# A change to a kernel

A Trainium2 kernel in raw Bass for eight cores. Each change is traced through the code before it is run; then its result is given, and at the end why.

## The inputs

From the reference program:

~~~python
D_MODEL = 1024
BATCH = 8
SEQ = 2048
DEPTH = 1
DEC_BATCH = 128
DEC_SEQ = 8
PAST_LEN = 16384
MIX_WIDTH = D_MODEL
A_WIDTH = MIX_WIDTH // 2
B_WIDTH = MIX_WIDTH - A_WIDTH
H_A = 4
DK_A = A_WIDTH // H_A
DV_A = A_WIDTH // H_A
H_B = 4
DK_B = B_WIDTH // H_B
DV_B = B_WIDTH // H_B
IN_WIDTH = 4 * A_WIDTH + 4 * B_WIDTH
D_FF = 2816
CONV_W = 3
CHUNK = 64
ROPE_BASE = 10000.0
EPS = 1e-6
F32 = jnp.float32
def setup_inputs(seed: int = 0) -> dict:
    key = jax.random.key(seed)
    ks = jax.random.split(key, 20)
    nrm = jax.random.normal
    return {
        "x_prompt": nrm(ks[0], (BATCH, SEQ, D_MODEL), F32),
        "x_sample": nrm(ks[1], (DEC_BATCH, DEC_SEQ, D_MODEL), F32),
        "state_hgrn": 0.3 * nrm(ks[2], (DEPTH, DEC_BATCH, H_A, DK_A, DV_A), F32),
        "state_ret": 0.3 * nrm(ks[3], (DEPTH, DEC_BATCH, H_B, DK_B, DV_B), F32),
        "state_conv": nrm(ks[4], (DEPTH, DEC_BATCH, CONV_W - 1, 2 * D_FF), F32),
        "w_norm1": 1.0 + 0.02 * nrm(ks[5], (DEPTH, D_MODEL), F32),
        "w_in": nrm(ks[6], (DEPTH, D_MODEL, IN_WIDTH), F32) * D_MODEL ** -0.5,
        "hgrn_lb": 0.1 * nrm(ks[7], (DEPTH + 1, A_WIDTH), F32),
        "hgrn_norm_w": 1.0 + 0.02 * nrm(ks[8], (DEPTH, DV_A), F32),
        "ret_norm_w": 1.0 + 0.02 * nrm(ks[9], (DEPTH, DV_B), F32),
        "w_out": nrm(ks[10], (DEPTH, MIX_WIDTH, D_MODEL), F32) * MIX_WIDTH ** -0.5,
        "w_norm2": 1.0 + 0.02 * nrm(ks[11], (DEPTH, D_MODEL), F32),
        "w_ffn_in": nrm(ks[12], (DEPTH, D_MODEL, 2 * D_FF), F32) * D_MODEL ** -0.5,
        "conv_w": nrm(ks[13], (DEPTH, CONV_W, 2 * D_FF), F32) * CONV_W ** -0.5,
        "conv_b": 0.02 * nrm(ks[14], (DEPTH, 2 * D_FF), F32),
        "w_ffn_out": nrm(ks[15], (DEPTH, D_FF, D_MODEL), F32) * D_FF ** -0.5,
        "w_norm_f": 1.0 + 0.02 * nrm(ks[16], (D_MODEL,), F32),
    }
~~~

## The kernel

This version passes the check below. Parts that the changes do not touch are left out, as marked.

~~~python
import contextlib
import numpy as np
import ml_dtypes
import concourse.bass as bass
import concourse.mybir as mybir
from concourse.bass_utils import run_bass_kernel_spmd
F32 = mybir.dt.float32
BF16 = mybir.dt.bfloat16
AF = mybir.ActivationFunctionType
ALU = mybir.AluOpType
AX = mybir.AxisListType
EPS = 1e-6
NT = 17
DFF = 2816
PAST_LEN = 16384
GAM = [1.0 - 2.0 ** (-5 - h) for h in range(4)]
FA, QA, RQ, RK, VA, VB, GA, GB = range(8)
WIN_COLS = [512, 0, 2048, 2560, 1024, 3072, 1536, 3584]
class Mem:
    def __init__(self, nc, base=16640, limit=229312):
        self.nc, self.off, self.limit, self.n = nc, base, limit, 0
    def alloc(self, name, shape, dtype):
        off = (self.off + 31) // 32 * 32
        self.n += 1
        t = self.nc.alloc_sbuf_tensor_at("%s_%d" % (name, self.n), list(shape), dtype, offset=off)
        self.off = off + int(np.prod(shape[1:])) * mybir.dt.size(dtype)
        assert self.off <= self.limit, (name, self.off, self.limit)
        return t
class Own:
    def __init__(self, sem):
        self.sem, self.n = sem, 0
    def mark(self, ins):
        ins.then_inc(self.sem, 1)
        self.n += 1
        return self.n
def build_program():
    nc = bass.Bass("TRN2", target_bir_lowering=False)
    def din(name, shape, dt=F32):
        return nc.dram_tensor(name, list(shape), dt, kind="ExternalInput").ap()
    def dout(name, shape, dt=F32):
        return nc.dram_tensor(name, list(shape), dt, kind="ExternalOutput").ap()
# ... lines 42 to 61 left out
    x1_d = nc.dram_tensor("x1s", [NT, 128, 1024], F32).ap()
    h2_d = nc.dram_tensor("h2s", [16, 128, 1024], BF16).ap()
    mem = Mem(nc)
    x1_off = mem.off + 4096
    X = [mem.alloc("X", [128, 1024], F32) for _ in range(4)]
# ... lines 67 to 74 left out
    E = [mem.alloc("E", [128, 8], F32) for _ in range(2)]
    ES = mem.alloc("ES", [128, 4, 16], F32)
# ... lines 77 to 80 left out
    S = nc.alloc_sbuf_tensor_at("S", [128, 8, 128], F32, offset=s_off)
# ... lines 82 to 167 left out
    PS = nc.alloc_psum_tensor("ps", [128, 4096], F32)
    PSb16 = PS[:].bitcast(BF16)
    def bank(i):
        return PS[:, i * 512:(i + 1) * 512]
    def quarter(i, h):
        return PS[:, i * 512 + h * 128:i * 512 + (h + 1) * 128]
    def bankb(i):
        return PSb16[:, i * 1024:(i + 1) * 1024]
    def eighthb(i, k):
        return PSb16[:, i * 1024 + k * 128:i * 1024 + (k + 1) * 128]
    def heads(ap, n=4):
        return ap.rearrange("p (h d) -> p h d", h=n)
    def over(ap, n):
        return ap.rearrange("p (h o) -> p h o", o=1).broadcast_to([128, n, 128])
    def rows(ap, n):
        return ap.rearrange("p (o d) -> p o d", o=1).broadcast_to([128, n, 128])
# ... lines 184 to 188 left out
    def tile_of(i):
        return 16 if i == 0 else i - 1
    def pos(k):
        return 0 if k == 16 else k + 1
    def par(i):
        return 1 if i == 0 else 0
    def gset(i):
        return 2 if i == 0 else (i - 1) % 2
    def xslot(k):
        return (17 if k == 16 else k + 1) % 4
    UNITS = {i: [i - 1] for i in range(1, 17)}
    STEP = {u: i for i in UNITS for u in UNITS[i]}
    def units(i):
        return UNITS[i] if i in UNITS else []
    def units_thru(i):
        return sum(len(UNITS[j]) for j in UNITS if j <= i)
    def first(i):
        return i if i < 3 else 0
    def t1bank(i):
        return (S0, S1, O1)[i] if i < 3 else S0
    def fbank(i):
        return (A, B, C)[i] if i < 3 else A
    def qbank(i):
        return (D, O0, O1)[i] if i < 3 else D
    def rqbank(i):
        return (A, C, O0)[i] if i < 3 else B
    def vabank(i):
        return (S0, S1)[i] if i < 2 else A
    def vbbank(i):
        return (S0, S1)[i] if i < 2 else B
    def gabank(i):
        return (C, D)[i] if i < 2 else C
    def gbbank(i):
        return (O0, O1)[i] if i < 2 else A
    def kTbank(i):
        return B if i < 2 else D
    def qkbank(i):
        return A if i < 2 else B
    def ogbank(k):
        return O1
    def sample_ft(st_, c):
        n = 22 * (st_ - 1) + c
        return 2 * (n // 3) + n % 3 if n >= 0 and n % 3 < 2 else -1
    def sample_pair(st_, c):
        n = 22 * (st_ - 1) + c
        return n // 3 if n >= 0 and n % 3 == 2 else -1
    DOWN = [[0, 1, 2, 3], [4, 5, 6, 7], [8, 9, 10, 11], [12, 16, 13, 14, 15]]
    DORD = [n for tl in DOWN for n in tl]
    XS2 = (2, 3, 0)
    with contextlib.ExitStack() as stack:
        def sem(name):
            return stack.enter_context(nc.semaphore(name))
        l_small, l_tab, l_convw, l_cbf, l_idf = sem("l_small"), sem("l_tab"), sem("l_convw"), sem("l_cbf"), sem("l_idf")
        l_x = [sem("l_x%d" % i) for i in range(4)]
        l_rope = [sem("l_rope%d" % i) for i in range(3)]
        l_win = [sem("l_win%d" % i) for i in range(8)]
        l_wout, l_wnf = sem("l_wout"), sem("l_wnf")
        l_wfi = [sem("l_wfi%d" % i) for i in range(10)]
        l_wfo = [sem("l_wfo%d" % i) for i in range(3)]
        l_sin, o_sin = [sem("l_sin%d" % i) for i in range(2)], [sem("o_sin%d" % i) for i in range(2)]
        l_sc, o_sc = [sem("l_sc%d" % i) for i in range(2)], [sem("o_sc%d" % i) for i in range(2)]
        o_x1 = [sem("o_x1_%d" % i) for i in range(4)]
        o_h2, l_h2, o_s, o_nc = sem("o_h2"), sem("l_h2"), sem("o_s"), sem("o_nc")
        l_r = [sem("l_r%d" % i) for i in range(3)]
        o_y = [sem("o_y%d" % i) for i in range(3)]
        own_a, own_d, own_p = sem("own_a"), sem("own_d"), sem("own_p")
        p_init, d_cst, a_cst = sem("p_init"), sem("d_cst"), sem("a_cst")
        a_sq, p_rs, a_xn, t_xn, d_hT = sem("a_sq"), sem("p_rs"), sem("a_xn"), sem("t_xn"), sem("d_hT")
        t_f, t_q, t_rk, t_va, t_vb, t_ga, t_gb = (sem("t_f"), sem("t_q"), sem("t_rk"), sem("t_va"), sem("t_vb"),
                                                  sem("t_ga"), sem("t_gb"))
        a_th, a_ff, a_kk, d_qT, d_kT, d_rope, p_rp = (sem("a_th"), sem("a_ff"), sem("a_kk"), sem("d_qT"), sem("d_kT"),
                                                      sem("d_rope"), sem("p_rp"))
        t_kT, t_qk, a_ktok, a_qk = sem("t_kT"), sem("t_qk"), sem("a_ktok"), sem("a_qk")
        a_va, a_vb, a_ga, a_gb = sem("a_va"), sem("a_vb"), sem("a_ga"), sem("a_gb")
        t_rq, t_q32, d_q32 = sem("t_rq"), sem("t_q32"), sem("d_q32")
        t_sc, d_scm = sem("t_sc"), sem("d_scm")
        t_o, t_u, d_S, p_S, p_Sb = sem("t_o"), sem("t_u"), sem("d_S"), sem("p_S"), sem("p_Sb")
        a_osq, d_mv, p_mv, p_nm, a_on, d_og = (sem("a_osq"), sem("d_mv"), sem("p_mv"), sem("p_nm"), sem("a_on"),
                                               sem("d_og"))
        t_og, a_ogT, t_y, d_x1 = sem("t_og"), sem("a_ogT"), sem("t_y"), sem("d_x1")
        a_sq2, p_rs2, a_xn2, t_xn2, d_h2 = sem("a_sq2"), sem("p_rs2"), sem("a_xn2"), sem("t_xn2"), sem("d_h2")
        a_sinb, d_qz, d_vb, t_so, a_so, t_us, d_us, p_sn, a_sn = (
            sem("a_sinb"), sem("d_qz"), sem("d_vb"), sem("t_so"), sem("a_so"), sem("t_us"), sem("d_us"), sem("p_sn"),
            sem("a_sn"))
        t_up, a_cv, a_cy, d_cv, p_cv, a_sgl, p_act = (sem("t_up"), sem("a_cv"), sem("a_cy"), sem("d_cv"), sem("p_cv"),
                                                      sem("a_sgl"), sem("p_act"))
        t_us2, p_ext, a_ext, a_cvs, d_cvs, p_nc, a_sgs, d_acs = (sem("t_us2"), sem("p_ext"), sem("a_ext"), sem("a_cvs"),
                                                                 sem("d_cvs"), sem("p_nc"), sem("a_sgs"), sem("d_acs"))
        t_dn, d_dn, a_ysq, p_yrs, d_y = sem("t_dn"), sem("d_dn"), sem("a_ysq"), sem("p_yrs"), sem("d_y")
        block = stack.enter_context(nc.Block())
        def sync(e):
            def load_x(i):
                e.dma_start(out=X[i % 4][:], in_=x_d[tile_of(i % 17) * 128:tile_of(i % 17) * 128 + 128, :]
                            ).then_inc(l_x[i % 4], 16)
            def load_rope(i):
                e.dma_start(out=rope[i % 3][:].rearrange("p a c -> p (a c)"), in_=rope_d[tile_of(i)]
                            ).then_inc(l_rope[i % 3], 16)
            def load_sin(u):
                if u >= 2:
                    e.wait_ge(o_sin[u % 2], 16 * (u // 2))
                c = 1024 * (u % 2)
                e.dma_start(out=Sin[u % 2][:].rearrange("p j v -> p (j v)"), in_=ss_d[u // 2, :, c:c + 1024]
                            ).then_inc(l_sin[u % 2], 16)
            def store_sin(u):
                c = 1024 * (u % 2)
                if u < 8:
                    e.wait_ge(p_sn, u + 1)
                else:
                    e.wait_ge(a_sn, u - 7)
                e.dma_start(out=nss_d[u // 2, :, c:c + 1024], in_=Sin[u % 2][:].rearrange("p j v -> p (j v)")
                            ).then_inc(o_sin[u % 2], 16)
            n_x1 = [0] * 4
            def store_x1(k):
                e.wait_ge(d_x1, k + 1)
                e.dma_start(out=x1_d[k], in_=X[xslot(k)][:]).then_inc(o_x1[xslot(k)], 16)
                n_x1[xslot(k)] += 1
            def store_h2(k):
                if 4 <= k < 16:
                    e.wait_ge(d_h2, k + 1)
                    e.dma_start(out=h2_d[k], in_=h2st[:].rearrange("p k t -> p (k t)")).then_inc(o_h2, 16)
            load_x(0)
            e.dma_start(out=small[:], in_=small_d).then_inc(l_small, 16)
            e.dma_start(out=cbf[:], in_=cbf_d).then_inc(l_cbf, 16)
            load_x(1)
            load_x(2)
            e.dma_start(out=tab[:], in_=tab_d).then_inc(l_tab, 16)
            for i in range(3):
                load_rope(i)
            load_sin(0)
            load_sin(1)
            e.dma_start(out=idf[:], in_=idf_d).then_inc(l_idf, 16)
            load_x(3)
            e.dma_start(out=convw[:], in_=convw_d).then_inc(l_convw, 16)
            e.wait_ge(d_rope, 1)
            load_rope(3)
            for i in range(2, 17):
                k1 = i - 3
                if k1 >= 0:
                    store_x1(k1)
                for u in units(i - 1):
                    store_sin(u)
                if i + 2 <= 17:
                    if k1 >= 0:
                        e.wait_ge(a_xn2, k1 + 1)
                        e.wait_ge(o_x1[xslot(k1)], 16 * n_x1[xslot(k1)])
                    else:
                        e.wait_ge(a_xn, 1)
                    load_x(i + 2)
                if i + 2 <= 16:
                    e.wait_ge(d_rope, i)
                    load_rope(i + 2)
                for u in units(i - 1):
                    if u + 2 <= 15:
                        load_sin(u + 2)
                if k1 >= 0:
                    store_h2(k1)
            store_x1(14)
            for u in units(16):
                store_sin(u)
            store_h2(14)
            e.wait_ge(p_S, 16)
            for h in range(8):
                e.dma_start(out=nhp_d[h] if h < 4 else nrp_d[h - 4], in_=S[:, h, :]).then_inc(o_s, 16)
            store_x1(15)
            store_h2(15)
            store_x1(16)
            e.wait_ge(o_s, 16 * 8)
            e.dma_start(out=wnf[:], in_=wnf_d).then_inc(l_wnf, 16)
            def load_sc(q):
                if q >= 2:
                    e.wait_ge(o_sc[q % 2], 16 * (q // 2))
                e.dma_start(out=scR[q % 2][:].rearrange("p f r -> p (f r)"), in_=sc_d[:, q * 128:(q + 1) * 128]
                            ).then_inc(l_sc[q % 2], 16)
            def store_sc(q):
                e.wait_ge(p_nc, 4 * (q + 1))
                e.dma_start(out=ncs_d[:, q * 128:(q + 1) * 128], in_=scR[q % 2][:].rearrange("p f r -> p (f r)")
                            ).then_inc(o_sc[q % 2], 16)
            e.wait_ge(a_xn2, 17)
            e.wait_ge(o_x1[1], 16 * 5)
            load_sc(0)
            load_sc(1)
            def load_r(r):
                if r < 3:
                    k = 13 + r
                    e.wait_ge(a_xn2, k + 1)
                    e.wait_ge(o_x1[XS2[r]], 16 * n_x1[XS2[r]])
                else:
                    e.wait_ge(o_y[r % 3], 16 * (r // 3))
                n = DORD[r]
                e.wait_ge(o_x1[xslot(n)], 16 * n_x1[xslot(n)])
                e.dma_start(out=X[XS2[r % 3]][:], in_=x1_d[n]).then_inc(l_r[r % 3], 16)
            for r in range(3):
                load_r(r)
            r = 0
            for s in range(4):
                for q in ((), range(3), range(3, 7), range(7, 11))[s]:
                    store_sc(q)
                    if q + 2 < 11:
                        load_sc(q + 2)
                if s < 3:
                    e.wait_ge(t_up, 44 * (s + 1))
                    e.wait_ge(o_h2, 16 * 12)
                    e.dma_start(out=h2T[:].rearrange("p n k t -> p n (k t)"),
                                in_=h2_d[4 * s + 4:4 * s + 8].rearrange("n p f -> p n f")).then_inc(l_h2, 16)
                if s == 3:
                    e.wait_ge(a_cy, 176)
                    e.dma_start(out=ncp_d, in_=carry[:, 0].rearrange("p f r -> p (f r)")).then_inc(o_nc, 16)
                for n in DOWN[s]:
                    e.wait_ge(d_y, r + 1)
                    e.dma_start(out=y_d[n * 128:(n + 1) * 128, :], in_=X[XS2[r % 3]][:]).then_inc(o_y[r % 3], 16)
                    if r + 3 < NT:
                        load_r(r + 3)
                    r += 1
            for i in range(2):
                e.wait_ge(o_sin[i], 16 * 8)
                e.wait_ge(o_sc[i], 16 * (6 - i))
            for i in range(3):
                e.wait_ge(o_y[i], 16 * ((NT - i + 2) // 3))
            e.wait_ge(o_nc, 16)
        def pool(e):
            own = Own(own_p)
            def load_win(m):
                e.dma_start(out=Win[:, m].rearrange("p k n -> p (k n)"), in_=w_in_d[m], max_dma_last_dim=8192
                            ).then_inc(l_win[m], 16)
            def load_wfi(m):
                e.dma_start(out=Wfi[:, 2 * m:2 * m + 2].rearrange("p c k a f -> p c (k a f)"),
                            in_=w_fi_d[:, 2 * m + 2:2 * m + 4], max_dma_last_dim=8192).then_inc(l_wfi[m + 1], 16)
            def load_wfo(j, ca, cb):
                e.dma_start(out=Wfo[:, ca:cb], in_=w_fo_d[:, ca:cb], max_dma_last_dim=8192).then_inc(l_wfo[j], 16)
            def rs0(i):
                e.wait_ge(a_sq, i + 1)
                k = own.mark(e.tensor_scalar(out=cst[:, 16 + i:17 + i], in0=cst[:, 13 + i:14 + i], scalar1=1.0 / 1024, scalar2=EPS,
                                             op0=ALU.mult, op1=ALU.add))
                e.wait_ge(own_p, k)
                e.tensor_tensor(out=cst[:, 19 + i:20 + i], in0=cst[:, 16 + i:17 + i], in1=mhalf, op=ALU.pow).then_inc(p_rs, 1)
            load_win(FA)
            load_win(QA)
            e.memset(zeros[:], 0.0)
            k = own.mark(e.memset(cst[:, 12:13], -0.5))
            e.wait_ge(own_p, k)
            load_win(RQ)
            load_win(RK)
            rs0(0)
            load_win(VA)
            rs0(1)
            load_win(VB)
            rs0(2)
            load_win(GA)
            load_win(GB)
            e.memset(S[:].rearrange("p h v -> p (h v)"), 0.0)
            for h in range(4):
                e.memset(E[0][:, 4 + h:5 + h], float(GAM[h] ** 128))
                e.memset(E[1][:, 4 + h:5 + h], float(GAM[h] ** 128))
            e.memset(qz[0][:], 0.0)
            e.memset(qz[1][:], 0.0).then_inc(p_init, 1)
            e.dma_start(out=Wout[:].rearrange("p k n -> p (k n)"), in_=w_out_d, max_dma_last_dim=8192).then_inc(l_wout, 16)
            def rsx(i):
                e.wait_ge(a_sq, i + 1)
                k = own.mark(e.tensor_scalar(out=st[:, 1:2], in0=st[:, 0:1], scalar1=1.0 / 1024, scalar2=EPS, op0=ALU.mult,
                                             op1=ALU.add))
                e.wait_ge(own_p, k)
                e.tensor_tensor(out=st[:, 2:3], in0=st[:, 1:2], in1=mhalf, op=ALU.pow).then_inc(p_rs, 1)
            def rs2(k_):
                e.wait_ge(a_sq2, k_ + 1)
                k = own.mark(e.tensor_scalar(out=st[:, 5:6], in0=st[:, 4:5], scalar1=1.0 / 1024, scalar2=EPS, op0=ALU.mult,
                                             op1=ALU.add))
                e.wait_ge(own_p, k)
                e.tensor_tensor(out=st[:, 6:7], in0=st[:, 5:6], in1=mhalf, op=ALU.pow).then_inc(p_rs2, 1)
            def rp(i):
                e.wait_ge(d_rope, i + 1)
                if i >= 1:
                    e.wait_ge(t_qk, i)
                if i >= 2:
                    e.wait_ge(t_u, i - 1)
                e.tensor_tensor(out=qtok[:], in0=rt[0][:, 0:4], in1=rt[1][:, 0:4], op=ALU.add)
                e.tensor_tensor(out=ktok[par(i)][:, 4:8], in0=rt[0][:, 4:8], in1=rt[1][:, 4:8], op=ALU.add).then_inc(p_rp, 1)
            def mvp(k):
                m = mv[k % 2]
                e.wait_ge(d_mv, k + 1)
                e.tensor_tensor(out=m[:, 32:40], in0=m[:, 24:32], in1=mhalf.broadcast_to([128, 8]), op=ALU.pow).then_inc(p_mv, 1)
                e.wait_ge(p_mv, k + 1)
                e.tensor_tensor(out=m[:, 40:44], in0=m[:, 4:8], in1=m[:, 36:40], op=ALU.mult).then_inc(p_nm, 1)
            def Ssc(k):
                e.wait_ge(d_S, k + 1)
                e.tensor_tensor(out=S[:], in0=S[:], in1=over(E[k % 2][:], 8), op=ALU.mult).then_inc(p_S, 1)
                if k < 15:
                    e.wait_ge(p_S, k + 1)
                    e.wait_ge(t_o, k + 1)
                    e.tensor_copy(out=Sb[:], in_=S[:]).then_inc(p_Sb, 1)
            def esc(u):
                h, j = u // 2, 8 * (u % 2)
                if h < 4:
                    e.wait_ge(d_us, u + 1)
                    e.tensor_tensor(out=Sin[u % 2][:], in0=Sin[u % 2][:], in1=over(ES[:, h, j:j + 8], 8), op=ALU.mult
                                    ).then_inc(p_sn, 1)
            rp(0)
            rp(1)
            for i in range(2, 17):
                k, k1 = i - 2, i - 3
                for u in units(i - 1):
                    esc(u)
                if i == 16:
                    e.wait_ge(t_f, 17)
                    load_wfi(FA)
                if i + 1 <= 16:
                    rsx(i + 1)
                if k1 >= 0:
                    rs2(k1)
                Ssc(k)
                if i == 16:
                    e.wait_ge(t_q, 17)
                    load_wfi(QA)
                    load_wfi(RQ)
                    load_wfi(RK)
                rp(i)
                mvp(k)
                if i == 4:
                    e.wait_ge(d_q32, 1)
                    e.dma_start(out=W01[:].rearrange("p c k a f -> p c (k a f)"), in_=w_fi_d[:, 0:2], max_dma_last_dim=8192
                                ).then_inc(l_wfi[0], 16)
                if i == 16:
                    for m, t in ((VA, t_va), (VB, t_vb), (GA, t_ga), (GB, t_gb)):
                        e.wait_ge(t, 17)
                        load_wfi(m)
            def tail(c):
                if c == 2:
                    Ssc(15)
                    rs2(14)
                    mvp(15)
                elif c == 4:
                    mvp(16)
                elif c == 6:
                    rs2(15)
                elif c == 8:
                    e.wait_ge(t_o, 16)
                    e.wait_ge(t_u, 16)
                    load_wfo(0, 0, 6)
                elif c == 9:
                    e.wait_ge(t_y, 34)
                    e.dma_start(out=Wfi[:, 16:20].rearrange("p c k a f -> p c (k a f)"), in_=w_fi_d[:, 18:22],
                                max_dma_last_dim=8192).then_inc(l_wfi[9], 16)
                    e.wait_ge(d_og, 17)
                    load_wfo(1, 6, 13)
                elif c == 10:
                    rs2(16)
                elif c == 13:
                    e.wait_ge(t_xn2, 17)
                    e.wait_ge(o_h2, 16 * 12)
                    load_wfo(2, 13, 22)
            def yrs(r):
                e.wait_ge(a_ysq, r + 1)
                k = own.mark(e.tensor_scalar(out=st[:, 9:10], in0=st[:, 8:9], scalar1=1.0 / 1024, scalar2=EPS, op0=ALU.mult,
                                             op1=ALU.add))
                e.wait_ge(own_p, k)
                if r >= 2:
                    e.wait_ge(d_y, r - 1)
                e.tensor_tensor(out=st[:, 10 + r % 2:11 + r % 2], in0=st[:, 9:10], in1=mhalf, op=ALU.pow).then_inc(p_yrs, 1)
            r = 0
            e.wait_ge(l_convw, 16)
            e.wait_ge(t_us, 32)
            def carried(s):
                w0, w1 = convw[:, 0:44], convw[:, 44:88]
                cold = carry[:, s % 2]
                e.wait_ge(a_cy, 44 * s)
                e.tensor_tensor(out=hl[:], in0=cold, in1=w0.rearrange("p (f o) -> p f o", o=1).broadcast_to([128, 44, 2]), op=ALU.mult)
                k = own.mark(e.tensor_tensor(out=hl1[:], in0=cold[:, :, 1], in1=w1, op=ALU.mult))
                e.wait_ge(own_p, k)
                return own.mark(e.tensor_tensor(out=hl[:, :, 0], in0=hl[:, :, 0], in1=hl1[:], op=ALU.add))
            for s in range(4):
                if s == 0:
                    tail(-1)
                else:
                    kc = carried(s)
                    e.wait_ge(own_p, kc)
                for c in range(22):
                    q = sample_ft(s, c)
                    if q >= 0:
                        ex3 = extS[q % 2][:].rearrange("p (j t) -> p j t", t=10)
                        sc3 = scR[(q // 4) % 2][:, q % 4, :].rearrange("p (j r) -> p j r", r=2)
                        e.wait_ge(l_sc[(q // 4) % 2], 16 * (q // 8 + 1))
                        if q >= 2:
                            e.wait_ge(d_cvs, q - 1)
                        if q == 0:
                            e.wait_ge(o_x1[1], 16 * 5)
                        e.tensor_copy(out=ex3[:, :, 0:2], in_=sc3).then_inc(p_ext, 1)
                    for part in (1, 0):
                        f = 44 * s + 2 * c + (1 - part)
                        gft = part * 22 + c
                        cv = cc[f % 4]
                        if s > 0:
                            e.wait_ge(d_cv, f + 1)
                            e.tensor_tensor(out=cv[:, 0:2], in0=cv[:, 0:2], in1=hl[:, gft, :], op=ALU.add).then_inc(p_cv, 1)
                    j = f // 2
                    e.wait_ge(a_sgl, j + 1)
                    if s > 0:
                        e.wait_ge(p_cv, f - 43)
                    else:
                        e.wait_ge(d_cv, f + 1)
                    if f == 1:
                        e.wait_ge(t_gb, 17)
                        e.wait_ge(t_qk, 17)
                        e.wait_ge(t_us, 32)
                        e.wait_ge(d_kT, 17)
                    if f == 39:
                        e.wait_ge(o_sin[0], 16 * 8)
                        e.wait_ge(o_sin[1], 16 * 8)
                    if c == 0 and s > 0:
                        e.wait_ge(t_dn, 2 * sum(len(DOWN[x]) for x in range(s)))
                    e.tensor_tensor(out=actT[:, c, :], in0=cc[f % 4][:], in1=sgl[j % 2][:], op=ALU.mult).then_inc(p_act, 1)
                    if q >= 0:
                        e.wait_ge(p_ext, q + 1)
                        e.wait_ge(a_ext, q + 1)
                        e.tensor_copy(out=sc3, in_=ex3[:, :, 8:10]).then_inc(p_nc, 1)
                    if s == 0:
                        tail(c)
                for n in DOWN[s]:
                    yrs(r)
                    r += 1
        def tensor(e):
            def T1(i):
                e.wait_ge(a_xn, i + 1)
                if i >= 3:
                    e.wait_ge(d_hT, i)
                    e.wait_ge(d_S, i - 2)
                    e.wait_ge(d_us, units_thru(i - 1))
                for k in range(8):
                    ins = e.transpose(out=eighthb(t1bank(i), k), in_=xn[first(i)][:, k * 128:(k + 1) * 128], identity=identb)
                ins.then_inc(t_xn, 1)
# ... lines 617 to 626 left out
            def Pq(i):
                e.wait_ge(l_win[QA], 16)
                if i >= 3:
                    e.wait_ge(a_ktok, i)
                    e.wait_ge(a_so, units_thru(i - 1) + min(len(units(i)), 1))
                for h in range(4):
                    for k in range(8):
# ... lines 634 to 636 left out
            def rowproj(bk, m, i):
                e.wait_ge(l_win[m], 16)
                for k in range(8):
                    ins = e.matmul(bank(bk), lhsT=hT[i % 3][:, k, :], rhs=Win[:, m, k, :], start=k == 0, stop=k == 7)
                return ins
# ... lines 642 to 661 left out
            def Pva(i):
                if i == 2:
                    e.wait_ge(a_qk, 2)
                elif i > 2:
                    e.wait_ge(a_th, i + 1)
                rowproj(vabank(i), VA, i).then_inc(t_va, 1)
            def Pvb(i):
                if i < 2:
                    e.wait_ge(a_va, i + 1)
                elif i == 2:
                    e.wait_ge(a_ktok, 2)
                else:
                    e.wait_ge(d_rope, i + 1)
                rowproj(vbbank(i), VB, i).then_inc(t_vb, 1)
            def Pga(i):
                if i < 2:
                    e.wait_ge(d_rope, 2)
                elif i == 2:
                    e.wait_ge(a_ga, 1)
                else:
                    e.wait_ge(d_rope, i + 1)
                rowproj(gabank(i), GA, i).then_inc(t_ga, 1)
            def Pgb(i):
                if i < 2:
                    e.wait_ge(d_rope, 3)
                else:
                    e.wait_ge(a_va, i + 1)
                rowproj(gbbank(i), GB, i).then_inc(t_gb, 1)
# ... lines 690 to 710 left out
            def q32T():
                e.wait_ge(l_idf, 16)
                e.wait_ge(d_rope, 2)
                e.wait_ge(a_vb, 2)
                for h in range(4):
                    e.transpose(out=quarter(S0, h), in_=qk32tok[:, 0, h, :], identity=idf[:])
                    ins = e.transpose(out=quarter(S1, h), in_=qk32tok[:, 1, h, :], identity=idf[:])
                ins.then_inc(t_q32, 1)
# ... lines 719 to 771 left out
            def Pog(k):
                e.wait_ge(d_og, k + 1)
                if k == 16:
                    e.wait_ge(d_x1, 16)
                for j in range(8):
                    ins = e.transpose(out=eighthb(ogbank(k), j), in_=og[:, j, :], identity=identb)
                ins.then_inc(t_og, 1)
# ... lines 779 to 790 left out
            def so(u):
# ... lines 792 to 798 left out
                else:
                    e.wait_ge(a_so, u)
                    e.wait_ge(a_ktok, STEP[u])
                if u != units(STEP[u])[0]:
                    e.wait_ge(d_qT, STEP[u] + 1)
                ov = quarter(D, 0)
# ... lines 805 to 849 left out
            for i in range(2, 17):
# ... lines 851 to 853 left out
                Psc(i - 1)
                for u in units(i):
                    so(u)
                if i > 2:
# ... lines 858 to 863 left out
                if i > 2:
                    Pq(i)
                for u in units(i):
                    su(u, i)
                Po(k)
# ... lines 869 to 877 left out
                Pqk(i)
            def tail(c):
                if c == 0:
                    Psc(16)
                    Pog(14)
                elif c == 1:
                    Py(14, 0)
                    Py(14, 1)
                    Pu(15)
                elif c == 2:
                    Po(15)
                elif c == 4:
                    T2(14)
                elif c == 5:
                    Pog(15)
                elif c == 6:
                    Py(15, 0)
                    Py(15, 1)
                elif c == 8:
                    Pog(16)
                elif c == 9:
                    T2(15)
                    Py(16, 0)
                    Py(16, 1)
                elif c == 12:
                    T2(16)
# ... lines 904 to 916 left out
            for s in range(4):
                if s > 0:
                    e.wait_ge(l_h2, 16 * s)
                for c in range(22):
# ... lines 921 to 954 left out
                    if s == 0:
                        tail(c)
                if s == 0:
                    e.wait_ge(d_x1, 17)
# ... lines 959 to 975 left out
        def scalar(e):
            own = Own(own_a)
            def sqx(i):
                e.wait_ge(l_x[i % 4], 16 * (i // 4 + 1))
                if i >= 3:
                    e.wait_ge(t_xn, i)
                e.activation(out=xn[first(i)][:], in_=X[i % 4][:], func=AF.Square,
                             accum_out=cst[:, 13 + i:14 + i] if i < 3 else st[:, 0:1]).then_inc(a_sq, 1)
            def xnx(i):
                e.wait_ge(p_rs, i + 1)
                e.activation(out=xn[first(i)][:], in_=X[i % 4][:], func=AF.Identity,
                             scale=cst[:, 19 + i:20 + i] if i < 3 else st[:, 2:3]).then_inc(a_xn, 1)
            def thx(i):
                e.wait_ge(t_f, i + 1)
                if i >= 3:
                    e.wait_ge(d_kT, i)
                e.activation(out=th[first(i)][:].rearrange("p h t -> p (h t)"), in_=bank(fbank(i)), func=AF.Tanh, scale=0.5).then_inc(a_th, 1)
            def ffx(i):
                e.wait_ge(a_th, i + 1)
                for h in range(4):
                    e.activation(out=(ff[first(i)][:, h, 0:128] if i > 0 else ff8[:, h, :]), in_=th[first(i)][:, h, :], func=AF.Identity, scale=c1[:, h:h + 1], bias=c0[:, h:h + 1]
                                 ).then_inc(a_ff, 1)
            def kkx(i):
                e.wait_ge(a_ff, 4 * i + 4)
                for h in range(4):
                    ins = e.activation(out=th[first(i)][:, h, :], in_=th[first(i)][:, h, :], func=AF.Identity, scale=nc1[:, h:h + 1],
                                       bias=c1[:, h:h + 1])
                ins.then_inc(a_kk, 1)
            def vax(i):
                e.wait_ge(t_va, i + 1)
                if i >= 2:
                    e.wait_ge(t_u, i - 1)
                e.activation(out=vv[par(i)][:, 0:4, :].rearrange("p h d -> p (h d)"), in_=bank(vabank(i)), func=AF.Copy).then_inc(a_va, 1)
# ... lines 1009 to 1017 left out
            def gax(i):
                e.wait_ge(t_ga, i + 1)
                if i >= 3:
                    e.wait_ge(d_og, i - 2)
                e.activation(out=sg[gset(i)][:, 0:4, :].rearrange("p h d -> p (h d)"), in_=bank(gabank(i)), func=AF.Silu).then_inc(a_ga, 1)
            def gbx(i):
                e.wait_ge(t_gb, i + 1)
                e.activation(out=sg[gset(i)][:, 4:8, :].rearrange("p h d -> p (h d)"), in_=bank(gbbank(i)), func=AF.Silu).then_inc(a_gb, 1)
            def ktx(i):
                e.wait_ge(t_kT, i + 1)
                if i >= 2:
                    e.wait_ge(t_u, i - 1)
                e.activation(out=ktok[par(i)][:, 0:4, :].rearrange("p h d -> p (h d)"), in_=bankb(kTbank(i))[:, 0:512], func=AF.Copy
                             ).then_inc(a_ktok, 1)
            def qkx(i):
                e.wait_ge(t_qk, i + 1)
                src = heads(bankb(qkbank(i)), 8)
                if i == 0:
                    e.activation(out=qTS[:, 4:8, :], in_=src[:, 0:4], func=AF.Copy)
                    e.activation(out=kTS[:, 4:8, :], in_=src[:, 4:8], func=AF.Copy).then_inc(a_qk, 1)
                else:
                    if i >= 2:
                        e.wait_ge(t_o, i - 1)
                        e.wait_ge(t_sc, i)
                    e.activation(out=qkT[:, :, 4:8, :], in_=src.rearrange("p (a h) t -> p a h t", a=2), func=AF.Copy).then_inc(a_qk, 1)
            def osq(k):
                if k < 16:
                    e.wait_ge(t_o, k + 1)
                    src = heads(PS[:, O0 * 512:(O1 + 1) * 512], 8)
                else:
                    e.wait_ge(a_so, 16)
                    src = oS[:]
                if k >= 1:
                    e.wait_ge(d_mv, k)
                else:
                    e.wait_ge(d_kT, 3)
                e.activation(out=sq[:], in_=src, func=AF.Square).then_inc(a_osq, 1)
            def onx(k):
                m = mv[k % 2]
                e.wait_ge(p_nm, k + 1)
                if k >= 1:
                    e.wait_ge(t_og, k)
                else:
                    e.wait_ge(d_kT, 3)
                for h in range(8):
                    src = quarter(O0 + h // 4, h % 4) if k < 16 else oS[:, h, :]
                    if h < 4:
                        ins = e.activation(out=og[:, h, :], in_=src, func=AF.Identity, scale=m[:, 32 + h:33 + h])
                    else:
                        ins = e.activation(out=og[:, h, :], in_=src, func=AF.Identity, scale=m[:, 32 + h:33 + h],
                                           bias=m[:, 36 + h:37 + h])
                ins.then_inc(a_on, 1)
            def ogTx(k):
                e.wait_ge(t_og, k + 1)
                if k >= 1:
                    e.wait_ge(t_y, 2 * k)
                src = heads(bankb(ogbank(k)), 8)
                e.activation(out=ogT[:, 0:4, :], in_=src[:, 0:4], func=AF.Identity, scale=nwa)
                e.activation(out=ogT[:, 4:8, :], in_=src[:, 4:8], func=AF.Identity, scale=nwb).then_inc(a_ogT, 1)
            def sq2(k):
                e.wait_ge(d_x1, k + 1)
                if k >= 1:
                    e.wait_ge(t_xn2, k)
                e.activation(out=xn2[:], in_=X[xslot(k)][:], func=AF.Square, accum_out=st[:, 4:5]).then_inc(a_sq2, 1)
            def xn2x(k):
                e.wait_ge(p_rs2, k + 1)
                e.activation(out=xn2[:], in_=X[xslot(k)][:], func=AF.Identity, scale=st[:, 6:7]).then_inc(a_xn2, 1)
            def sox(u):
                r0 = 64 * (u % 2)
                e.wait_ge(t_so, u + 1)
                if u == 0:
                    e.wait_ge(d_kT, 3)
                e.activation(out=oS[r0:r0 + 64, u // 2, :], in_=PS[r0:r0 + 64, D * 512:D * 512 + 128], func=AF.Copy).then_inc(a_so, 1)
            def cast(u):
                e.wait_ge(l_sin[u % 2], 16 * (u // 2 + 1))
                if u >= 1:
                    e.wait_ge(t_so, u)
                e.activation(out=Sinb[:], in_=Sin[u % 2][:], func=AF.Copy).then_inc(a_sinb, 1)
            def rets(u):
                if u >= 8:
                    e.wait_ge(d_us, u + 1)
                    e.activation(out=Sin[u % 2][:], in_=Sin[u % 2][:], func=AF.Copy, scale=float(GAM[u // 2 - 4] ** 8)
                                 ).then_inc(a_sn, 1)
            e.wait_ge(d_cst, 1)
            e.activation(out=cst[:, 28:32], in_=cst[:, 24:28], func=AF.Tanh, scale=0.5).then_inc(a_cst, 1)
            sqx(0)
            sqx(1)
            xnx(0)
            sqx(2)
            xnx(1)
            xnx(2)
            e.wait_ge(d_cst, 4)
            for i in range(3):
                thx(i)
                ffx(i)
                kkx(i)
            vax(0)
            vax(1)
            qkx(0)
            vbx(0)
            vbx(1)
            ktx(0)
            qkx(1)
            gax(0)
            gax(1)
            ktx(1)
            gbx(0)
            gbx(1)
            cast(0)
            sox(0)
            cast(1)
            for i in range(2, 17):
                k, k1 = i - 2, i - 3
                if i > 2:
                    thx(i)
                    ffx(i)
                for u in units(i):
                    sox(u)
                if i > 2:
                    ogTx(k1)
                    kkx(i)
                for u in units(i - 1):
                    rets(u)
                if i + 1 < NT:
                    sqx(i + 1)
                    xnx(i + 1)
                if k1 >= 0:
                    sq2(k1)
                    xn2x(k1)
                osq(k)
                for u in units(i + 1):
                    cast(u)
                vax(i)
                vbx(i)
                gax(i)
                gbx(i)
                ktx(i)
                qkx(i)
                onx(k)
            def tail(c):
                if c == -1:
                    for u in units(16):
                        rets(u)
                elif c == 0:
                    ogTx(14)
                elif c == 2:
                    osq(15)
                    sq2(14)
                elif c == 3:
                    onx(15)
                    xn2x(14)
                    osq(16)
                elif c == 5:
                    ogTx(15)
                    onx(16)
                elif c == 6:
                    sq2(15)
                elif c == 7:
                    xn2x(15)
                elif c == 8:
                    ogTx(16)
                elif c == 10:
                    sq2(16)
                elif c == 11:
                    xn2x(16)
            def silu(f):
                j = f // 2
                if f >= 44:
                    e.wait_ge(p_cv, f - 43)
                else:
                    e.wait_ge(d_cv, f + 1)
                if j >= 2:
                    e.wait_ge(p_act, j - 1)
                e.activation(out=sgl[j % 2][:], in_=cc[f % 4][:], func=AF.Silu).then_inc(a_sgl, 1)
            def silus(q):
                j = q // 2
                e.wait_ge(d_cvs, q + 1)
                if j >= 1:
                    e.wait_ge(d_acs, j)
                e.activation(out=sglS[:], in_=ccS[q % 2][:], func=AF.Silu).then_inc(a_sgs, 1)
            r = 0
            for s in range(4):
                if s == 0:
                    tail(-1)
                    e.wait_ge(t_us, 32)
                    e.wait_ge(t_so, 16)
                    e.wait_ge(l_convw, 16)
                for c in range(22):
                    for part in (1, 0):
                        f = 44 * s + 2 * c + (1 - part)
                        gft = part * 22 + c
                        cv, up = cc[f % 4], bank(f % 4)
                        e.wait_ge(t_up, f + 1)
                        if f >= 4:
                            g = f - 4
                            if g % 2:
                                e.wait_ge(p_act, g // 2 + 1)
                            else:
                                e.wait_ge(a_sgl, g // 2 + 1)
                        e.activation(out=cv[:], in_=up, func=AF.Identity, scale=convw[:, 88 + gft:89 + gft],
                                     bias=convw[:, 132 + gft:133 + gft]).then_inc(a_cv, 1)
                        if s >= 2 and c == 0 and part == 1:
                            e.wait_ge(p_cv, 44 * (s - 1))
                        e.activation(out=carry[:, (s + 1) % 2, gft, :], in_=up[:, 510:512], func=AF.Copy).then_inc(a_cy, 1)
                        if f % 2 == 1:
                            silu(f - 1)
                    q = sample_ft(s, c)
                    if q >= 0:
                        cS, pS = q // 2, 1 - q % 2
                        gft = pS * 22 + cS
                        up = quarter(O1, 0)
                        ex3 = extS[q % 2][:].rearrange("p (j t) -> p j t", t=10)
                        e.wait_ge(t_us2, q + 1)
                        if q == 0:
                            e.wait_ge(o_x1[1], 16 * 5)
                        if q >= 2:
                            e.wait_ge(p_nc, q - 1)
                            e.wait_ge(d_cvs, q - 1)
                            if q % 2:
                                e.wait_ge(d_acs, q // 2)
                            else:
                                e.wait_ge(a_sgs, q // 2)
                        e.activation(out=ex3[:, :, 2:10], in_=up.rearrange("p (j t) -> p j t", t=8), func=AF.Copy).then_inc(a_ext, 1)
                        e.activation(out=ccS[q % 2][:], in_=up, func=AF.Identity, scale=convw[:, 88 + gft:89 + gft],
                                     bias=convw[:, 132 + gft:133 + gft]).then_inc(a_cvs, 1)
                    j = sample_pair(s, c)
                    if j >= 0:
                        silus(2 * j)
                    if s == 0:
                        tail(c)
                for n in DOWN[s]:
                    e.wait_ge(d_dn, 2 * r + 2)
                    if r >= 1:
                        e.wait_ge(p_yrs, r)
                    e.activation(out=xj[:], in_=X[XS2[r % 3]][:], func=AF.Square, accum_out=st[:, 8:9]).then_inc(a_ysq, 1)
                    r += 1
        def vector(e):
            own = Own(own_d)
            def hTx(i):
                e.wait_ge(t_xn, i + 1)
                if i >= 3:
                    e.wait_ge(t_gb, i - 2)
                e.tensor_tensor(out=hT[i % 3][:], in0=heads(bankb(t1bank(i)), 8), in1=wn1b, op=ALU.mult).then_inc(d_hT, 1)
            marks = {}
            def scan(i):
                p_ = Pc[first(i)]
                if i >= 3:
                    e.wait_ge(d_kT, i)
                    e.wait_ge(d_qT, i)
                    e.wait_ge(own_d, marks["E"])
                if i == 0:
                    e.wait_ge(a_ff, 4)
                    f3, p3 = ff8.rearrange("p h (j t) -> p (h j) t", t=8), p_[:].rearrange("p h (j t) -> p (h j) t", t=8)
                    for a, b, d in ((f3, p3, 1), (p3, f3, 2), (f3, p3, 4)):
                        e.tensor_tensor(out=b[:, :, d:8], in0=a[:, :, d:8], in1=a[:, :, 0:8 - d], op=ALU.mult)
                        k = own.mark(e.tensor_copy(out=b[:, :, 0:d], in_=a[:, :, 0:d]))
                        e.wait_ge(own_d, k)
                    marks["P"] = k
                    marks["E"] = own.mark(e.tensor_copy(out=ES[:], in_=p_[:].rearrange("p h (j t) -> p h j t", t=8)[:, :, :, 7]))
                    return
                for h in range(4):
                    e.wait_ge(a_ff, 4 * i + h + 1)
                    ins = e.tensor_tensor_scan(out=p_[:, h, :], data0=ff[first(i)][:, h, 0:128], data1=zeros[:], initial=1.0,
                                               op0=ALU.mult, op1=ALU.add)
                marks["P"] = own.mark(ins)
                e.wait_ge(own_d, marks["P"])
                if i >= 3:
                    e.wait_ge(p_S, i - 2)
                marks["E"] = own.mark(e.tensor_copy(out=E[(i - 1) % 2][:, 0:4], in_=p_[:, :, 127]))
            def recip(i):
                e.wait_ge(own_d, marks["P"])
                if i == 0:
                    marks["R"] = own.mark(e.reciprocal(out=ff8, in_=Pc[0][:]))
                    return
                f_ = ff[first(i)]
                k = own.mark(e.reciprocal(out=f_[:, :, 128:129], in_=Pc[first(i)][:, :, 127:128]))
                e.wait_ge(own_d, k)
                for h in range(4):
                    ins = e.tensor_tensor_scan(out=f_[:, h, 127:0:-1], data0=f_[:, h, 127:0:-1], data1=zeros[:, 0:127],
                                               initial=f_[:, h, 128:129], op0=ALU.mult, op1=ALU.add)
                marks["R"] = own.mark(ins)
            def qTx(i):
                src = heads(bank(qbank(i)))
                e.wait_ge(t_q, i + 1)
# ... lines 1302 to 1340 left out
            def q32():
                e.wait_ge(t_q32, 1)
                e.tensor_copy(out=qk32[:, 0, 4:8], in_=heads(bank(S0)))
                e.tensor_copy(out=qk32[:, 1, 4:8], in_=heads(bank(S1))).then_inc(d_q32, 1)
            def mask(i):
                e.wait_ge(t_sc, i + 1)
                if i >= 2:
                    e.wait_ge(t_o, i - 1)
                e.tensor_tensor(out=scmS[:] if i == 0 else scm[:], in0=heads(PS[:, S0 * 512:(S1 + 1) * 512], 8),
                                in1=rows(maskS if i == 0 else maskP, 8), op=ALU.mult).then_inc(d_scm, 1)
            def Sadd(k):
                e.wait_ge(t_u, k + 1)
                if k >= 1:
                    e.wait_ge(p_Sb, k)
                e.tensor_tensor(out=S[:], in0=heads(PS[:, S0 * 512:(S1 + 1) * 512], 8), in1=S[:], op=ALU.add).then_inc(d_S, 1)
# ... lines 1356 to 1374 left out
            def ogx(k):
                e.wait_ge(a_on, k + 1)
                e.wait_ge(a_gb, pos(k) + 1)
                e.tensor_tensor(out=og[:], in0=og[:], in1=sg[gset(pos(k))][:], op=ALU.mult).then_inc(d_og, 1)
            def x1x(k):
                if k == 16:
                    e.wait_ge(l_x[1], 16 * 5)
                for hf in range(2):
                    Xh = X[xslot(k)][:, hf * 512:(hf + 1) * 512]
                    e.wait_ge(t_y, 2 * k + hf + 1)
                    ins = e.tensor_tensor(out=Xh, in0=bank(O0 + hf), in1=Xh, op=ALU.add)
                ins.then_inc(d_x1, 1)
# ... lines 1387 to 1408 left out
            def vb(u):
                h = u // 2
                if u % 2 == 0:
                    if u >= 2:
                        e.wait_ge(t_us, 2 * u)
                    e.tensor_tensor(out=vblk[:], in0=vv[1][:, h:h + 1, :].broadcast_to([128, 4, 128]), in1=over(vmask, 4),
                                    op=ALU.mult).then_inc(d_vb, 1)
            def uadd(u):
                e.wait_ge(a_sinb, u + 1)
                for gi in range(2):
                    Sf = Sin[u % 2][:, 4 * gi:4 * gi + 4].rearrange("p j v -> p (j v)")
                    e.wait_ge(t_us, 2 * u + gi + 1)
                    ins = e.tensor_tensor(out=Sf, in0=bank(S0 + gi), in1=Sf, op=ALU.add)
                ins.then_inc(d_us, 1)
# ... lines 1423 to 1433 left out
            def keys(i):
                recip(i)
                kTx(i)
# ... lines 1437 to 1450 left out
            for i in range(2, 17):
                k, k1 = i - 2, i - 3
                for u in units(i):
                    vb(u)
                mask(i - 1)
# ... lines 1456 to 1463 left out
                Sadd(k)
                for u in units(i):
                    uadd(u)
                stats(k)
# ... lines 1468 to 1473 left out
                if i > 2:
                    qTx(i)
                for u in units(i + 1):
                    upre(u)
            def tail(c):
                if c == -1:
                    ogx(14)
                elif c == 0:
                    mask(16)
                elif c == 1:
                    x1x(14)
                    Sadd(15)
                elif c == 2:
                    stats(15)
                elif c == 3:
                    stats(16)
                elif c == 4:
                    ogx(15)
                    h2x(14)
                elif c == 6:
                    ogx(16)
                    x1x(15)
                elif c == 9:
                    h2x(15)
                elif c == 10:
                    x1x(16)
                elif c == 12:
                    h2x(16)
            def products(q):
                e.wait_ge(a_sgs, q // 2 + 1)
                e.wait_ge(d_cvs, q + 1)
                e.tensor_tensor(out=actS[:, q // 2, :], in0=ccS[q % 2][:], in1=sglS[:], op=ALU.mult).then_inc(d_acs, 1)
            def yx(r):
                xs = X[XS2[r % 3]]
                if r == 0:
                    e.wait_ge(l_wnf, 16)
                e.wait_ge(p_yrs, r + 1)
                e.scalar_tensor_tensor(out=xs[:], in0=xs[:], scalar=st[:, 10 + r % 2:11 + r % 2], in1=wnf[:], op0=ALU.mult, op1=ALU.mult
                                       ).then_inc(d_y, 1)
            nd = r = 0
            for s in range(4):
                if s == 0:
                    tail(-1)
                for c in range(22):
                    for part in (1, 0):
# ... lines 1519 to 1545 left out
                    if s == 0:
                        tail(c)
                    if c == 1 and s > 0:
                        yx(r)
# ... lines 1550 to 1590 left out
FT_ORDER = [p * 22 + c for c in range(22) for p in (1, 0)]
_CACHE = {}
def kernel(x_prompt, x_sample, state_hgrn, state_ret, state_conv, w_norm1, w_in, hgrn_lb,
# ... lines 1594 to 1632 left out
    R = res.results
# ... lines 1634 to 1646 left out
~~~

## The check

Each version is built for the chip and then run in the instruction-level simulator with its race detector on. The run must end, and the outputs must be finite and agree with the reference within bounds. A version can fail by a data race, a semaphore race, a deadlock, NaN or inf, wrong values, a read of memory that it has not written, or a refusal by the build. The simulator fills memory that was never written with NaN and refuses most reads of bytes that still belong to an earlier tile.

## Change 1, to the kernel above

~~~diff
--- before.py
+++ after.py
@@ -323,10 +323,12 @@
             load_rope(3)
             for i in range(2, 17):
                 k1 = i - 3
+                for u in units(i - 1):
+                    store_sin(u)
+                    if u + 2 <= 15:
+                        load_sin(u + 2)
                 if k1 >= 0:
                     store_x1(k1)
-                for u in units(i - 1):
-                    store_sin(u)
                 if i + 2 <= 17:
                     if k1 >= 0:
                         e.wait_ge(a_xn2, k1 + 1)
@@ -337,9 +339,6 @@
                 if i + 2 <= 16:
                     e.wait_ge(d_rope, i)
                     load_rope(i + 2)
-                for u in units(i - 1):
-                    if u + 2 <= 15:
-                        load_sin(u + 2)
                 if k1 >= 0:
                     store_h2(k1)
             store_x1(14)
@@ -483,10 +482,9 @@
                                     ).then_inc(p_sn, 1)
             rp(0)
             rp(1)
+            esc(0)
             for i in range(2, 17):
                 k, k1 = i - 2, i - 3
-                for u in units(i - 1):
-                    esc(u)
                 if i == 16:
                     e.wait_ge(t_f, 17)
                     load_wfi(FA)
@@ -502,6 +500,8 @@
                     load_wfi(RK)
                 rp(i)
                 mvp(k)
+                for u in units(i):
+                    esc(u)
                 if i == 4:
                     e.wait_ge(d_q32, 1)
                     e.dma_start(out=W01[:].rearrange("p c k a f -> p c (k a f)"), in_=w_fi_d[:, 0:2], max_dma_last_dim=8192
@@ -1136,8 +1136,6 @@
                 if i > 2:
                     ogTx(k1)
                     kkx(i)
-                for u in units(i - 1):
-                    rets(u)
                 if i + 1 < NT:
                     sqx(i + 1)
                     xnx(i + 1)
@@ -1145,6 +1143,8 @@
                     sq2(k1)
                     xn2x(k1)
                 osq(k)
+                for u in units(i):
+                    rets(u)
                 for u in units(i + 1):
                     cast(u)
                 vax(i)
@@ -1155,10 +1155,7 @@
                 qkx(i)
                 onx(k)
             def tail(c):
-                if c == -1:
-                    for u in units(16):
-                        rets(u)
-                elif c == 0:
+                if c == 0:
                     ogTx(14)
                 elif c == 2:
                     osq(15)
@@ -1198,7 +1195,6 @@
             r = 0
             for s in range(4):
                 if s == 0:
-                    tail(-1)
                     e.wait_ge(t_us, 32)
                     e.wait_ge(t_so, 16)
                     e.wait_ge(l_convw, 16)
~~~

### Trace

1. Hunks, in order.
 - Sync loop: `store_sin(u)` and `load_sin(u + 2)` for `units(i - 1)` move to the top of trip i, ahead of `store_x1(k1)`. Touches `Sin[0..1]`, `l_sin`, `o_sin`, `p_sn`, `a_sn`.
 - Sync loop: the old `load_sin` after `load_rope` goes.
 - Pool: `esc(0)` moves before the loop, and the top-of-trip `esc` goes.
 - Pool: `esc(u)` for `units(i)` follows `mvp(k)`.
 - Scalar: `rets` for `units(i - 1)` before `sqx` goes.
 - Scalar: `rets` for `units(i)` follows `osq(k)`.
 - Scalar tail: branch c == -1 and its call go.

2. Coverage. `UNITS[i] = [i - 1]`. Pool: `esc(0)`, then i=2..16 give u=1..15; `if h < 4` makes 8..15 empty. Scalar: i=2..16 give u=1..15; `if u >= 8` leaves 8..15. Old `rets(0)` was empty. Each unit is scaled once, in the same order, so `p_sn` ends at 8 and `a_sn` at 8.

3. Does Pool's order really change? Old: ..., `mvp(k)`, W01 or `load_wfi`, then next trip `esc(i-1)`. New: `mvp(k)`, `esc(i-1)`, then those DMAs. Only i=4 has a real crossing: `esc(3)` now precedes W01; at i=16 `esc(15)` is empty. `esc(3)` waits `d_us` >= 4, and `mvp(2)` has already waited `d_mv` >= 3. In Vector, `uadd(3)` precedes `stats(2)`. The new wait cannot stall behind W01, whose wait is `d_q32`.

4. Sync, trip i=2: `store_sin(0)` waits `p_sn` >= 1, from `esc(0)`; `load_sin(2)` waits `o_sin[0]` >= 16, posted by that store. Trip 3: `p_sn` >= 2 from `esc(1)` in Pool trip 2, then `o_sin[1]` >= 16. Trip 10: `store_sin(8)` waits `a_sn` >= 1, and `load_sin(10)` waits `o_sin[0]` >= 80; units 0, 2, 4, 6, 8 give five stores. Trip 16: `store_sin(14)` waits `a_sn` >= 7 and there is no load. After the loop `store_sin(15)` waits 8.

5. Does `load_sin` lose a needed wait by passing `a_xn2` and `o_x1`? Those protect X slots. The old contents of `Sin` are read by `cast(u)`, `uadd`, the scaling and the store; `uadd` waits `a_sinb`, the scaling waits `d_us`, the store waits the scaling. `o_sin` at its full 16 per store means, as the Trainium skill's DMA page says, that all of it has finished. The reload is ordered. `cast(u)` waits `l_sin` before the next increment can be issued, through the same chain.

6. Can Sync now hang ahead of `store_x1` and `load_x(i+2)`? Trip i waits on scaling of u=i-2. Scalar does that in step i-1, after `sqx(i)`, whose X was loaded in Sync trip i-2, and `xn2x(i-4)`. Pool does it in step i-1 after `rp(i-1)`; its rope was loaded in trip i-3. Neither needs trip i's X or rope. `cast(i)` at Scalar step i needs `load_sin(i)`, now issued earlier than before.

7. Can `rets(u)` block Scalar too early? At step i it waits `d_us` >= i, before `cast(i)`, `vax(i)`, `onx(k)`. `uadd(i-1)` waits `a_sinb` >= i, from `cast(i-1)` in step i-1, and `t_us` >= 2i. Tensor runs `su(u, i)` before `Po(k)`, and `osq(k)` has already waited `t_o` >= k+1. `su` follows `Pq(i)`, needing `a_ktok` >= i from the previous step and `a_so` >= i from `sox(i-1)` above `rets`.

8. Vector before `uadd`: `vb`, `mask(i-1)`, some left-out calls, `Sadd(k)`. `Sadd(k)` needs `p_Sb` >= k, from Pool's preceding step. `T1(i+1)` waits `d_us` >= `units_thru(i)` = i, so `hTx(i+1)` cannot lie before `uadd`. `keys(i)` and `x1x(k1)`, if there, lean on `kkx(i)` and `ogTx(k1)`, which stand above `rets`. The calls of lines 1456 to 1463 are unseen, so no cycle is visible in them.

9. Scaling in place: does anything still read unscaled `Sin`? `so` works from `Sinb`, cast earlier, and `su` feeds S0 and S1. `uadd` is the last unscaled use and `d_us` increments on its second add. The increment rides the second add; the wait on it by another engine covers the first, since the skill calls VectorE strict FIFO.

10. Removed waits: Scalar's tail `rets(15)` waited `d_us` >= 16; the same wait now comes earlier on the same queue, so nothing later loses it. `f == 39` in Pool still waits both `o_sin` at 128, eight stores each.

11. Weighing: the riskiest access is `load_sin(u + 2)` overwriting `Sin`, closed by `e.wait_ge(o_sin[u % 2], 16 * (u // 2))`; the riskiest wait is `rets` after `osq(k)`, closed by `su` standing before `Po(k)`. A pass is forecast, with the left-out Vector calls as the remaining doubt.

Verdict before the run: it passes the check (chance of passing: 90 in 100).

### Result

The version passed the check.

## Why change 1 passed

A near version deadlocked:

~~~text
DeadlockException: Deadlock detected!
simulate(): machine quiescent with 5 timeline(s) still parked — deadlock:
  Core 0: SP is stuck at I-235 (EventSemaphore, just before kernel.py:298): p_sn (Sem222) is 7 and must be >= 8. Everything found on this core that adds to it has run; PL I-713 (TensorTensor, kernel.py:481) is the last in program order.
  Core 0: PE is stuck at I-4291 (EventSemaphore, just before kernel.py:639): a_va (Sem186) is 9 and must be >= 10. ACT I-9844 (Activation, kernel.py:1007) would add 1, but comes 5 instructions after I-9839, where ACT is stuck; 7 more instructions would add to it.
[cut]
~~~

From that version to this one:

~~~diff
--- before.py
+++ after.py
@@ -483,4 +483,5 @@
             rp(0)
             rp(1)
+            esc(0)
             for i in range(2, 17):
                 k, k1 = i - 2, i - 3
~~~

The weak place is the shift of the scaling by one trip. Pool's loop now runs `esc(u)` for `units(i)`, so i = 2..16 gives u = 1..15, and unit 0 is scaled only by `esc(0)` before the loop. With it, u = 0..7 each add one to `p_sn`, which ends at 8, what `e.wait_ge(p_sn, u + 1)` asks of `store_sin(7)`. That count is the deciding rule, and it comes from the code.

The near version lacks only that line. Its seven scalings stop `p_sn` at 7, and the message shows SP needing 8, with everything that adds to it already run. `load_sin(9)` stands behind `store_sin(7)` on Sync, so Scalar is likely held in `cast(9)`, which waits `l_sin[1]` at 80. `vax(9)` follows it, which fits `a_va` at 9 where PE needs 10, as in `Pgb(9)`. Until then each `store_sin(u)` passed on the count of `esc(u+1)`, so unit 0 would also have been stored unscaled (values not run to the end).

`rets(0)` was always empty, so Scalar needs no such line. The earlier reload stays ordered by `e.wait_ge(o_sin[u % 2], 16 * (u // 2))`.

On a chip. No chip run of this version is shown, and a pass in the simulator leaves that open.

The trace in hindsight. The forecast was right. Step 2 decided it: it listed `esc(0)` plus u = 1..15 and ended `p_sn` and `a_sn` at 8 each, the very total that the near version misses. Steps 4 to 7 then closed the reload and the earlier waits; the recount gives five stores on slot 0 before `load_sin(10)` (80), eight stores per slot (128), and `d_us` >= i for `rets` in step i.



Step 8 leaned on the left-out Vector calls, and step 3 on `stats` for `d_mv`. The pass settles step 8's doubt about a cycle, in the simulator. Step 9 infers completion from strict FIFO.

To carry over. When a loop's work on unit i - 2 is moved to handle unit i - 1 in the same trip, list the units that the loop still covers and check that the first one is done before the loop, so that every counted wait reaches its total.
